# A change to a kernel

A Trainium2 kernel in raw Bass. Each change is traced through the code before it is run; then its result is given, and at the end why.

## The inputs

From the reference program:

~~~python
D_MODEL = 1024
BATCH = 1
SEQ = 256
DEPTH = 2
GRID_W = 64
HEAD_DIM = 128
ATTN_WIDTH = D_MODEL
N_HEADS = ATTN_WIDTH // HEAD_DIM
N_KV_HEADS = 2
GROUP = N_HEADS // N_KV_HEADS
KV_WIDTH = N_KV_HEADS * HEAD_DIM
Q_BLOCK = 128
ROPE_THETA = 10000.0
ROPE_HALF = HEAD_DIM // 2
POOL_WINDOWS = (2, 4, 8, 16)
N_POOL_GROUPS = 4
POOL_WIDTH = D_MODEL // 2
POOL_GROUP_DIM = POOL_WIDTH // N_POOL_GROUPS
IN_COLS = ATTN_WIDTH + 2 * KV_WIDTH + POOL_WIDTH + 2 * D_MODEL
N_PEER_HEADS = 8
PEER_QUERY_DIM = 512
SUBKEY_DIM = PEER_QUERY_DIM // 2
N_KEYS = 128
N_EXPERTS = N_KEYS * N_KEYS
PEER_TOPK = 16
TOKEN_BLOCK = 128
N_ADA = 6
EPS = 1e-6
CTX_LEN = 256
N_HEADS_2 = 16
HEAD_DIM_2 = D_MODEL // N_HEADS_2
D_FF = 2816
N_MIXERS = 2
NA_KH_MAX = 8
NA_KW = 16
NA_QC = 16
NA_KBW = 2 * NA_KW
CONV_W = 3
ROPE_BASE = 10000.0
N_MOD = 9
N_NA_LAYERS = (DEPTH + N_MIXERS - 1) // N_MIXERS
N_CONV_LAYERS = DEPTH // N_MIXERS
DN_ALPHA = (2.0 * DEPTH) ** 0.25
LN_EPS = 1e-6
def setup_inputs(seed=0):
    out = dict(first_inputs(seed))
    for name, value in second_inputs(seed + 1).items():
        if name != "x":
            out[name + "_2"] = value
    return out
def setup_inputs(seed=0):
    import zlib
    import numpy as np
    out = dict(_drawn_inputs(seed))
    spreads = {}
    factors = {'ada_b': 3.935,
     'norm_mix_w': 3.745,
     'q_norm_w': 8.0,
     'k_norm_w': 8.0,
     'pool_scale': 4.09,
     'norm_ffn_w': 2.795,
     'ctx_2': 200.0,
     'ada_b_2': 4.44,
     'na_rpb_2': 64.0,
     'c_ctx_2': 8.0}
    for name, (base, spread) in spreads.items():
        noise = np.random.default_rng([zlib.crc32(name.encode()), seed]).standard_normal(out[name].shape)
        drawn = base * np.exp(spread * noise) if base else spread * noise
        out[name] = jnp.asarray(drawn.astype(out[name].dtype))
    for name, factor in factors.items():
        out[name] = (out[name] * factor).astype(out[name].dtype)
    return out
~~~

## The kernel

This version passes the check below. Parts that the changes do not touch are left out, as marked.

~~~python
from collections import namedtuple
import numpy as np
import concourse.bass as bass
from concourse import mybir
from concourse.alu_op_type import AluOpType as ALU
F32 = mybir.dt.float32
F32R = mybir.dt.float32r
U32 = mybir.dt.uint32
ACT = mybir.ActivationFunctionType
AX = mybir.AxisListType
P = 128
D = 1024
KT = D // P
T = 256
TT = T // P
DEPTH = 2
GRID_W = 64
# ... lines 18 to 28 left out
NA_KW = 16
# ... lines 30 to 32 left out
ADA2_GATES = 6
ADA2_CHOICE = (0, 6)
ADA2_FIRST = (0, ADA2_CHOICE[0] + ADA2_GATES)
UNIT = 1024
HALF = UNIT // 2
Stage = namedtuple("Stage", "name units split source q s r g")
def plan():
    rows = []
    sources = {}
    placed = 0
    def add(name, units, split, groups=0, source=None, skip=0):
        nonlocal placed
        if source == "qkv_matrix" and source not in sources:
            sources[source] = placed
            placed += 24
        if source is None:
            sources[name] = placed
            placed += units
            rows.append((name, units, split, sources[name], groups))
        else:
            rows.append((name, units, split, sources[source] + skip, groups))
    add("ada1.0", 48, False)
    for l in range(DEPTH):
# ... lines 56 to 62 left out
        if l == 0:
            add("ada1.1", 48, False)
        if ADA2_CHOICE[l]:
            add(f"ada2_choice.{l}", KT * ADA2_CHOICE[l], False)
        add(f"ada2_gates.{l}", KT * ADA2_GATES, False)
# ... lines 68 to 79 left out
    for name, units, split, source, groups in rows:
        out[name] = Stage(name, units, split, source, q, s, r, g)
        q += units
        s += units * split
        r += units * (not split)
        g += groups
    return out, placed
# ... lines 87 to 111 left out
TABLES = [("ident", P), ("iota", P), ("cos1", T), ("sin1", T), ("swap1", P), ("inv_count", POOL_GROUPS * T),
# ... lines 113 to 131 left out
def build(nc, ctx, stream, columns, tables, x_in, ctx_in, rpb, out):
    stages, _ = plan()
# ... lines 134 to 136 left out
    def sb(name, shape, dt=F32):
        return ctx.enter_context(nc.sbuf_tensor(name, shape, dt))
    def sem(name):
        return ctx.enter_context(nc.semaphore(name))
    X = sb("X", [P, KT, T])
    XH = sb("XH", [P, KT, T], F32R)
    XL = sb("XL", [P, KT, T], F32R)
    raw = sb("raw", [P, 4, UNIT])
    wh = sb("wh", [P, 4, HALF], F32R)
    wl = sb("wl", [P, 4, HALF], F32R)
    AH = sb("AH", [P, 2, T], F32R)
    AL = sb("AL", [P, 2, T], F32R)
    AG = sb("AG", [P, 2, T])
    AP_ = sb("AP_", [P, 2, T])
    arena_at = -(-nc.sbuf_base // 32) * 32
    arena = sb("arena", [P, T * KEYS])
    def in_arena(name, shape, at, dt):
        return nc.alloc_sbuf_tensor_at(name, shape, dt, offset=arena_at + 4 * at)
    cols = sb("cols", [P, n_cols])
    ident = sb("ident", [P, P])
    iota = sb("iota", [P, P])
    mean_d = sb("mean_d", [P, P])
    head_pick = sb("head_pick", [P, 2 * QK_HEADS - 1])
    eps = sb("eps", [P, 1])
    cs = sb("cs", [P, 3, KT])
    cs2 = sb("cs2", [P, KT, 2])
    mod1 = sb("mod1", [P, DEPTH, 48])
    mod2 = sb("mod2", [P, DEPTH, 72, 2])
    mod2_flat = mod2[:, :, :, :].rearrange("p l n c -> p (l n c)")
    scale = sb("scale", [P, KT])
    coef = sb("coef", [P, 2, KT])
    view_coef = sb("view_coef", [P, 2, KT])
    routed = sb("routed", [P, 3, T])
# ... lines 170 to 176 stand in the diff
        return arena[:, at:at + n]
    def tiles(at, n, w=T):
        return arena[:, at:at + n * w].rearrange("p (n w) -> p n w", w=w)
    def spread(view, n):
        return view.unsqueeze(1).broadcast_to([P, n, view.shape[-1]])
    def column(name, k=0, n=1):
        at = col_at[name][0]
        return cols[:, at + k:at + k + n]
    gates = arena[:, :].rearrange("p (t j) -> p t j", j=KEYS)
    PROJ, SQ, QW, ROT, ROPED, RMS = 0, 8192, 10752, 13312, 15872, 18432
    POOLX = 18944
    VN, PR, PT = 20992, 21504, 22528
    TAB1 = 23552
    PAD, S2, S4, S8, S16, PM = 25216, 26304, 27392, 28208, 28752, 29024
    MODUL, ATTNO = 12288, 8192
    PADW = T + 16
    QUERY, SCORES, REPL, CAND, CREPL, EQ, PICK = 0, 8192, 12288, 14336, 16384, 18432, 20480
    VALS, IDXU, IDXF = 22528, 22784, 23040
    TOPV, TOPU, TOPA, TOPB, TMPU = 23296, 23424, 23552, 23680, 24192
    CHOICES = 24320
    def one_hots(k):
# ... lines 198 to 209 left out
    swap1 = A(TAB1 + 2 * T, P)
    inv_count = tiles(TAB1 + 2 * T + P, POOL_GROUPS)
    cos2, sin2 = A(TAB2, T), A(TAB2 + T, T)
    cos2_q, sin2_q = A(TAB2 + 2 * T, T), A(TAB2 + 3 * T, T)
    swap2 = A(TAB2 + 4 * T, P)
    mask = A(TAB2 + 4 * T + P, GRID_W)
    TURN_BANKS = (0, 1, 2, 3, 6)
    raw_ready = [sem(f"raw_ready{i}") for i in range(4)]
    hi_ready = sem("hi_ready")
    lo_ready = sem("lo_ready")
    halves_free = sem("halves_free")
    raw_used = sem("raw_used")
    group_free = sem("group_free")
    prepared = sem("prepared")
    x_loaded = sem("x_loaded")
    tables_loaded = sem("tables_loaded")
    bias_loaded = sem("bias_loaded")
    stored = sem("stored")
    constants_set = sem("constants_set")
    silu_ready = sem("silu_ready")
    rows_copied = sem("rows_copied")
# ... lines 231 to 236 stand in the diff
    rms_ready = sem("rms_ready")
    m_ready = sem("m_ready")
    xh_ready = sem("xh_ready")
    xl_ready = sem("xl_ready")
    centred = sem("centred")
    act_fn = sem("act_fn")
    ah_ready = sem("ah_ready")
    act_ready = sem("act_ready")
    dve_step = sem("dve_step")
    act_step = sem("act_step")
    space_free = sem("space_free")
    x_done = sem("x_done")
    head_squares = sem("head_squares")
    head_sums = sem("head_sums")
    head_rms = sem("head_rms")
    v_transposed = sem("v_transposed")
    v_ready = sem("v_ready")
    weighted = sem("weighted")
    swapped = sem("swapped")
    roped = sem("roped")
    gates_sig = sem("gates_sig")
# ... lines 258 to 287 left out
    BATCHES = T // BATCH
    ROUND = BATCHES // ADA2_GATES // 2 * 2
    REST = range(ROUND * ADA2_GATES, BATCHES)
    block = ctx.enter_context(nc.Block())
    def mod_places(name):
        return 0 if name.startswith("ada1") else 64
    ADA_STAGES = sum(name.startswith("ada") for name in stages)
# ... lines 295 to 300 left out
    def _(sp):
        seen = Seen()
        def released(unit):
            for st in stages.values():
                if st.q <= unit < st.q + st.units:
                    k = unit - st.q
                    return (lo_ready, 2 * (st.s + k) + 2) if st.split else (raw_used, st.r + k + 1)
        sp.dma_start(cols[:, :], columns).then_inc(prepared, 16)
        sp.dma_start(ident[:, :], tables[:, tab_at["ident"][0]:tab_at["ident"][0] + P]).then_inc(prepared, 16)
        sp.dma_start(iota[:, :], tables[:, tab_at["iota"][0]:tab_at["iota"][0] + P]).then_inc(prepared, 16)
        sp.dma_start(X[:, :, :], x_in).then_inc(x_loaded, 16)
        for st in stages.values():
            for k in range(4 if st.units >= 4 else st.units):
# ... lines 314 to 316 left out
                sp.dma_start(raw[:, q % 4, :], stream[st.source + k, :, :]).then_inc(raw_ready[q % 4], 16)
            rounds = (st.units - 4) // 4
            if rounds > 0:
                per = 8 if st.split else 4
                with sp.Fori(0, rounds) as i:
                    for b in range(4):
                        q = st.q + 4 + b
                        s, v = released(q - 4)
                        sp.wait_ge(s, v + per * i)
                        sp.dma_start(raw[:, q % 4:q % 4 + 1, :],
                                     stream[bass.ds(st.source + 4 + b + 4 * i, 1), :, :]
                                     .rearrange("a p n -> p a n")).then_inc(raw_ready[q % 4], 16)
            for k in range(4 + 4 * max(rounds, 0), st.units):
                q = st.q + k
                sp.wait_ge(*released(q - 4))
                sp.dma_start(raw[:, q % 4, :], stream[st.source + k, :, :]).then_inc(raw_ready[q % 4], 16)
        for k in range(0, KT, 2):
            sp.wait_ge(x_done, KT * DEPTH + k + 2)
            sp.dma_start(out[:, k:k + 2, :], X[:, k:k + 2, :]).then_inc(stored, 16)
        sp.wait_ge(stored, 16 * KT // 2)
    @block.gpsimd
    def _(pool):
# ... lines 339 to 345 stand in the diff
        picks = [0]
        read_by = [0]
        def pick_vectors(name, nv):
            st = stages[name]
            vectors = cs[:, 0, :].unsqueeze(2) if nv == 1 else cs2[:, :, :]
            zeros = spread(head_pick[:, 0:nv], KT)
            if read_by[0]:
                pool.wait_ge(raw_used, read_by[0])
            pool.memset(pick[:, :, :], 0.0).then_inc(picked, 1)
            pool.wait_ge(picked, picks[0] + 1)
            pool.tensor_copy(pick[:, :, nv:2 * nv], vectors).then_inc(picked, 1)
            with pool.Fori(1, st.units // KT) as i:
                pool.wait_ge(raw_used, st.r + KT * i)
                pool.tensor_copy(pick[:, :, bass.ds(nv * i, nv)], zeros).then_inc(picked, 1)
                pool.tensor_copy(pick[:, :, bass.ds(nv + nv * i, nv)], vectors).then_inc(picked, 1)
            picks[0] += 2 * (st.units // KT)
            read_by[0] = st.r + st.units
        for l in range(DEPTH):
            if l:
                pool.wait_ge(space_free, l)
            pool.dma_start(A(TAB1, 2 * T + P + POOL_GROUPS * T),
# ... lines 367 to 376 stand in the diff
        pool.dma_start(A(TAB2, 4 * T + P + GRID_W), tables[:, at2:at2 + 4 * T + P + GRID_W]).then_inc(tables_loaded, 16)
        for qb in range(TT):
            for r2 in range(2):
                row = 2 * qb + r2
                dst = arena[64 * r2:64 * r2 + 64, BIAS + qb * HEADS2 * T:BIAS + (qb + 1) * HEADS2 * T]
                pool.dma_start(dst.rearrange("p (h r) -> p h r", h=HEADS2),
                               rpb[:, :, (7 - row) * GRID_W:(7 - row + ROWS) * GRID_W]).then_inc(bias_loaded, 16)
        pool.wait_ge(xl_ready, made["ffn.0.0"])
        pool.tensor_scalar(tiles(CTX, KT), tiles(CTX, KT), ALPHA, None, ALU.mult).then_inc(view_ready, 1)
        for n, name in enumerate(("ffn.0.0.x", "qkv", "ffn.0.1", "ffn.1.0", "conv_in", "ffn.1.1")):
            pool.wait_ge(xl_ready, made[name])
            pool.wait_ge(view_coef_ready, n + 1)
            pool.tensor_tensor(X[:, :, :], X[:, :, :], spread(A(RMS2, T), KT), ALU.mult).then_inc(view_step, 1)
            pool.wait_ge(view_step, n + 1)
            for k in range(KT):
                factor, shift = view_coef[:, 0, k:k + 1], view_coef[:, 1, k:k + 1]
                pool.tensor_scalar(X[:, k, :], X[:, k, :], factor, shift, ALU.mult, ALU.add).then_inc(view_ready, 1)
    @block.scalar
    def _(act):
        seen = Seen()
        steps = Steps()
        raws = {}
        def hi(st, k, i=0, per=0):
            s, q = st.s + k, st.q + k
            for half in range(2):
                if half == 0:
                    act.wait_ge(raw_ready[q % 4], 16 * (q // 4 + 1) + 4 * per * i)
                n = 2 * s + half
                act.wait_ge(halves_free, n + 1 + 2 * per * i)
                act.activation(wh[:, n % 4, :], raw[:, q % 4, HALF * half:HALF * (half + 1)],
                               ACT.Copy).then_inc(hi_ready, 1)
        def group_done(st, k, i=0, per=0):
            act.wait_ge(halves_free, SLOTS + 2 * (st.s + k + 1) + 2 * per * i)
        def product(st, evacuate=None, a=0, b=None, then=None):
            b = st.units if b is None else b
            count = b - a - (b == st.units)
# ... lines 413 to 420 left out
            if rounds:
                with act.Fori(0, rounds) as i:
# ... lines 423 to 426 left out
            if b == st.units:
# ... lines 428 to 430 left out
        def to_arena(at, func=ACT.Copy, scale=1.0):
# ... lines 432 to 435 left out
        def pairs(st, nin, func, hooks=None, then=None):
# ... lines 437 to 440 left out
            def first(j, i, body):
# ... lines 442 to 453 left out
            for j in range(peeled):
                first(j, 0, 0)
# ... lines 456 to 460 left out
            with act.Fori(0, loops) as i:
                for b in range(peeled, peeled + body):
                    first(b, i, body)
                    fn(b, i, body)
                    last(b, i, body)
            for j in range(peeled + loops * body, count - 1):
                first(j, 0, 0)
                fn(j, 0, 0)
                last(j, 0, 0)
            fn(count - 1, 0, 0)
            last(count - 1, 0, 0)
            if then is not None:
                hi(then, 0)
        def operand(ks, source, shift=None, pair=first_pair):
            for k in ks:
                act.wait_ge(m_ready, seen("m_ready"))
                if shift is None:
                    act.activation(pair[0][:, k, :], source[:, k, :], ACT.Copy).then_inc(xh_ready, 1)
                else:
                    act.activation(pair[0][:, k, :], source[:, k, :], ACT.Identity, bias=shift(k)).then_inc(xh_ready, 1)
        def squares(view, sq, semaphore, name):
            for k in range(KT):
                if name is not None:
                    act.wait_ge(semaphore, seen(name))
                act.activation(A(sq + k * T, T), view[:, k, :], ACT.Square).then_inc(squares_ready, 1)
        def root(bank, dst):
# ... lines 487 to 500 stand in the diff
            for half in range(2):
                act.activation(rows[0:nv * n, HALF * half:HALF * (half + 1)],
                               banks[6 + half][0:nv * n, :], ACT.Copy).then_inc(rows_copied, 1)
            act.wait_ge(mod_turned, seen("mod_turned"))
            act.activation(dst.rearrange("p (b f v) -> p f b v", f=KT, v=nv),
                           banks[4][:, 0:nv * n * KT].rearrange("p (f b v) -> p f b v", f=KT, v=nv),
                           ACT.Copy).then_inc(mod_copied, 1)
        def blocks_of(first, n):
            return mod2_flat[:, 2 * KT * first:2 * KT * (first + n)]
        rms = A(RMS, T)
        modul = tiles(MODUL, KT)
        ada("ada1.0", 1, mod1[:, 0, :])
        hi(stages["w_in.0"], 0)
        act.wait_ge(x_loaded, 16)
        for l in range(DEPTH):
            squares(X, SQ, *((x_done, "x_done") if l else (None, None)))
            root(banks[6][:, 0:T], rms)
            operand(range(KT), modul, lambda k: mod1[:, l, k:k + 1])
            st = stages[f"w_in.{l}"]
            product(st, to_arena(PROJ), 0, 12)
            act.wait_ge(group_free, 2 + st.g + QK_HEADS)
# ... lines 522 to 524 left out
            act.activation(A(VN, 512), banks[7][:, :], ACT.Copy).then_inc(v_ready, 1)
# ... lines 526 to 543 left out
            for h in range(HEADS):
# ... lines 545 to 548 left out
                act.activation(A(PT + (h % 2) * 512, 512), banks[2 + h % 2][:, :], ACT.Copy).then_inc(pt_copied, 1)
# ... lines 550 to 552 left out
                act.activation(XH[:, h, :], banks[6 + h % 2][:, 0:T], ACT.Copy).then_inc(xh_ready, 1)
# ... lines 554 to 558 left out
            for k in range(1, st.units):
# ... lines 560 to 570 left out
            for c in range(4):
                for tt in range(TT):
                    if tt == 0:
                        act.wait_ge(route_scores, seen("route_scores"))
                    else:
                        act.wait_ge(raw_used, stages[f"sub_keys.{l}"].r + c + 1)
                    act.activation(A(SCORES + tt * LISTS * KEYS + c * 512, 512), banks[6 + tt][:, :],
                                   ACT.Copy).then_inc(route_evacuated, 1)
            if l == 0:
                ada("ada1.1", 1, mod1[:, 1, :])
            if ADA2_CHOICE[l]:
                ada(f"ada2_choice.{l}", 2, blocks_of(ADA2_FIRST[l], ADA2_CHOICE[l]))
            for tt in range(TT):
                act.wait_ge(top_shifted, seen("top_shifted"))
                w = A(CHOICES + 384 * tt + 256, P)
                act.activation(w, w, ACT.Exp).then_inc(top_exp, 1)
            first = l * BATCHES
            def lows(k, i=0):
                act.wait_ge(hot_step, first + k + 1 + ROUND * i)
                _, unweighted, _, low = one_hots(k)
                for b in range(BATCH):
                    t = BATCH * (k + ROUND * i) + b
                    last = act.activation(low[:, b * P:(b + 1) * P], unweighted[:, b * P:(b + 1) * P], ACT.Copy,
                                          scale=routed[:, 2, bass.ds(t, 1)])
                last.then_inc(low_ready, 1)
            def spread_gates(k, i=0):
                act.wait_ge(onehots_free, 2 + first + k + 1 + ROUND * i)
                act.activation(arena[:, bass.ds((k + ROUND * i) * BATCH * KEYS, BATCH * KEYS)], banks[k % 2][:, :],
                               ACT.Copy).then_inc(gate_banks_free, 1)
            with act.Fori(0, ADA2_GATES) as i:
                for k in range(ROUND):
                    lows(k, i)
                    if k:
                        spread_gates(k - 1, i)
                spread_gates(ROUND - 1, i)
# ... lines 606 to 612 stand in the diff
        def shift_of(l, base, side):
            return lambda k: mod2[:, l, base + k:base + k + 1, side]
        shift = lambda k: coef[:, 1, k:k + 1]
        def stream_root(bank, updates):
            if updates:
                act.wait_ge(view_ready, 1 + KT * updates)
            root(bank, rms)
        def layer_norm(updates):
            seen("stat_ready")
            squares(X, ZSQ, centred, "centred")
            stream_root(banks[7][:, 0:T], updates)
        operand(range(KT), modul, shift_of(0, 0, 1))
        hooks = {0: lambda: squares(X, ZSQ, x_done, "x_done"), 4: lambda: stream_root(banks[6][:, 0:T], 0)}
        for n in range(4):
            hooks[6 + n] = lambda n=n: operand((2 * n, 2 * n + 1), modul, shift_of(0, 0, 0), second_pair)
        pairs(stages["ffn.0.0"], 2, ACT.Silu, hooks, then=stages["ffn.0.0.x"])
        def context_squares():
            seen("stat_ready")
            squares(ctx_tiles, ZSQ, centred, "centred")
        hooks = {1: context_squares, 4: lambda: stream_root(banks[7][:, 0:T], 1)}
        for n in range(4):
            hooks[8 + n] = lambda n=n: operand((2 * n, 2 * n + 1), modul, shift)
        pairs(stages["ffn.0.0.x"], 2, ACT.Silu, hooks, then=stages["kv_ctx"])
        st = stages["kv_ctx"]
# ... lines 637 to 646 left out
        product(st, keep, 15, 16, then=stages["qkv"])
        def values(kts):
            for kt in kts:
                for c in range(2):
                    act.wait_ge(v_transposed, seen("v_transposed"))
                    act.activation(A(VNAT + kt * D + c * 512, 512), banks[6 + c][:, :], ACT.Copy).then_inc(v_ready, 1)
        st = stages["qkv"]
        product(st, to_arena(QT), 0, 4)
        values((2, 3))
        product(st, to_arena(QT), 4, 24, then=stages["na_o"])
# ... lines 657 to 669 left out
        for h in range(HEADS2):
            hh = DEPTH * HEADS + h
            for half in range(2):
# ... lines 673 to 675 left out
                act.activation(A(PT2 + (h % 2) * 1024 + half * 512, 512), banks[2 + half][:, :],
                               ACT.Copy).then_inc(pt_copied, 1)
            if h % 2 == 0 and h:
                act.wait_ge(pv_done, hh)
                k = h // 2 - 1
                act.activation(XH[:, k, :], banks[6 + k % 2][:, 0:T], ACT.Copy).then_inc(xh_ready, 1)
# ... lines 682 to 684 left out
        act.activation(XH[:, KT - 1, :], banks[6 + (KT - 1) % 2][:, 0:T], ACT.Copy).then_inc(xh_ready, 1)
# ... lines 686 to 706 left out
    def _(dve):
# ... lines 708 to 715 left out
        def lo(st, k, i=0, per=0):
            s, q = st.s + k, st.q + k
            for half in range(2):
                n = 2 * s + half
                dve.wait_ge(hi_ready, n + 1 + 2 * per * i)
                tt_op(wl[:, n % 4, :], raw[:, q % 4, HALF * half:HALF * (half + 1)], wh[:, n % 4, :].bitcast(F32),
                      SUB).then_inc(lo_ready, 1)
        def group_done(st, k, i=0, per=0):
            dve.wait_ge(halves_free, SLOTS + 2 * (st.s + k + 1) + 2 * per * i)
        def product(st, evacuate=None, a=0, b=None, then=None):
            b = st.units if b is None else b
            count = b - a - (b == st.units)
# ... lines 728 to 735 left out
            if rounds:
                with dve.Fori(0, rounds) as i:
# ... lines 738 to 741 left out
            if b == st.units:
# ... lines 743 to 750 left out
        def pairs(st, nin, combine, hooks=None, then=None):
# ... lines 752 to 755 left out
            def first(j, i, body):
# ... lines 757 to 777 left out
            for j in range(peeled):
                first(j, 0, 0)
# ... lines 780 to 784 left out
            with dve.Fori(0, loops) as i:
                for b in range(peeled, peeled + body):
                    first(b, i, body)
                    middle(b, i, body)
                    last(b, i, body)
            for j in range(peeled + loops * body, count - 1):
                first(j, 0, 0)
# ... lines 792 to 808 left out
        def scaled(ks, src, dst, factor, over=None):
            for k in ks:
                if over is None:
                    ins = dve.tensor_scalar(dst[:, k, :], src[:, k, :], factor(k), None, MUL)
                else:
                    ins = dve.scalar_tensor_tensor(dst[:, k, :], src[:, k, :], factor(k), over, MUL, MUL)
                ins.then_inc(m_ready, 1)
        def operand(src, dst, factor, shift, over=None, pair=first_pair):
            scaled((0, 1), src, dst, factor, over)
            for k in range(KT):
                rest((k,), dst, shift, pair)
                if k + 2 < KT:
                    scaled((k + 2,), src, dst, factor, over)
# ... lines 822 to 825 left out
        def scale_plus_one(dst, src, weight=None):
            step(dve.tensor_scalar(dst, src, 1.0, None, ADD))
            settle()
            if weight is not None:
                step(tt_op(dst, dst, weight, MUL))
                settle()
        def add_bias(l, which, copied):
            dve.wait_ge(mod_copied, copied)
# ... lines 834 to 849 left out
        for l in range(DEPTH):
# ... lines 851 to 943 left out
            dve.wait_ge(raw_used, stages[f"pool_mix.{l}"].r + 1)
# ... lines 945 to 951 left out
            for k in range(1, po.units):
# ... lines 953 to 976 left out
            for tt in range(TT):
# ... lines 978 to 1032 left out
                for side, top, dst in ((0, TOPA, RI), (1, TOPB, RJ)):
# ... lines 1034 to 1039 left out
                    step(dve.reduce_sum(A(dst, P), tiles(PICK, P, TOPK), AX.X))
# ... lines 1041 to 1063 left out
            first = l * BATCHES
            with dve.Fori(0, BATCHES // 2) as i:
                for k in range(2):
                    t = BATCH * k + 2 * BATCH * i
                    hot_j, unweighted, high, _ = one_hots(k)
                    dve.wait_ge(onehots_free, first + k + 1 + 2 * i)
# ... lines 1070 to 1073 left out
                    dve.wait_ge(hot_step, first + k + 1 + 2 * i)
# ... lines 1075 to 1084 left out
            dve.sem_inc(space_free, 1)
# ... lines 1086 to 1162 left out
        st = stages["kv_ctx"]
# ... lines 1164 to 1176 left out
        st = stages["qkv"]
        dve.wait_ge(bias_loaded, 16 * TT * 2)
        both = A(BIAS, TT * HEADS2 * T).rearrange("p (n c) -> p n c", c=GRID_W)
# ... lines 1180 to 1251 left out
        st = stages["conv_in"]
# ... lines 1253 to 1285 left out
    def _(pe):
        seen = Seen()
        acts = [0]
        pe.sem_inc(halves_free, SLOTS)
        pe.sem_inc(onehots_free, 2)
        pe.sem_inc(group_free, 2)
        pe.sem_inc(gate_banks_free, 2)
# ... lines 1293 to 1296 left out
        def tile(st, k, i, per, out, pair):
            awaited = st.name in made and k == 0 and per == 0
            for half in range(2):
                n = 2 * (st.s + k) + half
                pe.wait_ge(lo_ready, n + 1 + 2 * per * i)
                for kk in range(4):
                    kt = 4 * half + kk
                    if awaited:
                        pe.wait_ge(xl_ready, made[st.name] - KT + kt + 1)
                    last = three(out, n, P * kk, P * (kk + 1), pair[0][:, kt, :], pair[1][:, kt, :], kt == 0,
                                 kt == KT - 1)
                last.then_inc(halves_free, 1)
        def product(st, a=0, b=None, pair=first_pair):
            b = st.units if b is None else b
# ... lines 1311 to 1317 left out
            if rounds:
                with pe.Fori(0, rounds) as i:
# ... lines 1320 to 1323 left out
        def outer(st, k, i, per, moving_h, moving_l, first, final):
            for half in range(2):
                n = 2 * (st.s + k) + half
                pe.wait_ge(lo_ready, n + 1 + 2 * per * i)
                for kk in range(4):
                    o = 4 * half + kk
                    last = three(banks[o // 2][:, (o % 2) * T:(o % 2 + 1) * T], n, P * kk, P * (kk + 1), moving_h,
                                 moving_l, first and o % 2 == 0, final and o % 2 == 1, True)
                last.then_inc(halves_free, 1)
        def pairs(st, nin, hooks=None, pair=first_pair, before_acc=None):
# ... lines 1334 to 1337 left out
            def first(j, i, body):
# ... lines 1339 to 1347 left out
            first(-1, 0, 0)
# ... lines 1349 to 1351 left out
            for j in range(peeled):
                first(j, 0, 0)
                if j == 0 and before_acc is not None:
                    before_acc()
                last(j, 0, 0, start=j == 0)
                if j in hooks:
                    hooks[j]()
            loops = (count - 1 - peeled) // body
            with pe.Fori(0, loops) as i:
                for b in range(peeled, peeled + body):
                    first(b, i, body)
                    last(b, i, body)
            for j in range(peeled + loops * body, count - 1):
                first(j, 0, 0)
                last(j, 0, 0)
            last(count - 1, 0, 0, final=True)
            acts[0] += count
        def finish_acc():
            pe.drain().then_inc(acc_done, 1)
        def column_mean(view, bank, semaphore, name):
            for k in range(KT):
                pe.wait_ge(semaphore, seen(name))
                last = pe.matmul(bank[:, 0:T], mean_d[:, :], view[:, k, :], start=k == 0, stop=k == KT - 1)
            last.then_inc(stat_ready, 1)
        def mean_square(sq, bank):
# ... lines 1377 to 1382 stand in the diff
            if kt == 0 and halves[0] == 0:
                pe.wait_ge(picked, 2 * (blocks[0] + 1) + 2 * i)
            if halves[0] == 0:
                pe.wait_ge(raw_ready[q % 4], 16 * (q // 4 + 1) + 32 * i)
            for half in halves:
                matmul = pe.matmul(banks[6 + half][0:n_rows, :], pick[:, kt, nv:nv + n_rows],
                                   raw[:, q % 4, HALF * half:HALF * (half + 1)],
                                   start=first and kt == 0, stop=last and kt == KT - 1)
# ... lines 1391 to 1423 stand in the diff
            st = stages[f"w_in.{l}"]
            product(st, 0, 14)
            pe.wait_ge(group_free, 2 + st.g + 12)
            for g in range(KV_HEADS):
                for kt in range(TT):
                    last = pe.transpose(banks[7][:, (g * 2 + kt) * P:(g * 2 + kt + 1) * P],
                                        A(PROJ + (10 + g) * T + kt * P, P), ident[:, :])
            last.then_inc(v_transposed, 1)
            pe.wait_ge(head_squares, l + 1)
            for h in range(QK_HEADS):
                last = pe.matmul(banks[6][0:QK_HEADS, 0:T], head_pick[:, QK_HEADS - 1 - h:2 * QK_HEADS - 1 - h],
                                 A(SQ + h * T, T), start=h == 0, stop=h == QK_HEADS - 1)
            last.then_inc(head_sums, 1)
            product(st, 14, 16)
            pe.wait_ge(weighted, 2 * (l + 1))
            for c in range(5):
                if c == 4:
                    product(st, 16, 17)
                    pe.wait_ge(head_rms, l + 1)
                pe.matmul(banks[TURN_BANKS[c]][:, :], swap1, A(QW + 512 * c, 512), start=True,
                          stop=True).then_inc(swapped, 1)
            product(st, 17, 20)
            pe.wait_ge(head_inverse, l + 1)
            for c in range(5):
                pe.wait_ge(turned_used, 5 * l + c + 1)
                for h in (2 * c, 2 * c + 1):
                    last = pe.matmul(banks[TURN_BANKS[c]][:, (h % 2) * T:(h % 2 + 1) * T],
                                     ident[0:QK_HEADS, h:h + 1].broadcast_to([QK_HEADS, P]),
# ... lines 1452 to 1460 left out
            def turn_probs(h):
# ... lines 1462 to 1465 left out
                for qb in range(TT):
                    for kt in range(TT):
                        last = pe.transpose(banks[2 + h % 2][:, kt * T + qb * P:kt * T + (qb + 1) * P],
                                            A(PR + (h % 2) * 512 + qb * T + kt * P, P), ident[:, :])
# ... lines 1470 to 1476 left out
            for h in range(HEADS):
# ... lines 1478 to 1485 left out
                for kt in range(TT):
                    last = pe.matmul(banks[6 + h % 2][:, 0:T], A(VN + (h // 4) * T + kt * P, P),
                                     A(PT + (h % 2) * 512 + kt * T, T), start=kt == 0, stop=kt == TT - 1)
# ... lines 1489 to 1492 left out
            pe.wait_ge(raw_ready[pm.q % 4], 16 * (pm.q // 4 + 1))
            pe.wait_ge(pool_ready, l + 1)
            for g in range(POOL_GROUPS):
                last = pe.matmul(banks[g // 2][:, (g % 2) * T:(g % 2 + 1) * T], raw[:, pm.q % 4, g * P:(g + 1) * P],
                                 A(PM + g * T, T), start=True, stop=True)
            last.then_inc(raw_used, 1)
# ... lines 1499 to 1501 left out
            for k in range(POOL_GROUPS):
                outer(st, k, 0, 0, pool_pair[0][:, k, :], pool_pair[1][:, k, :], k == 0, k == POOL_GROUPS - 1)
            finish_acc()
            product(stages[f"w_out.{l}"])
            mean_square(SQ, banks[6])
            product(stages[f"query.{l}"])
            st = stages[f"sub_keys.{l}"]
            pe.wait_ge(group_free, 2 + stages[f"query.{l}"].g + 32)
            for c in range(4):
                q = st.q + c
                pe.wait_ge(raw_ready[q % 4], 16 * (q // 4 + 1))
                for tt in range(TT):
                    if c:
                        pe.wait_ge(route_evacuated, 8 * l + 2 * (c - 1) + tt + 1)
                    for n in range(4):
                        for dt in range(2):
                            last = pe.matmul(banks[6 + tt][:, n * P:(n + 1) * P],
                                             A(QUERY + (2 * (4 * c + n) + dt) * T + tt * P, P),
                                             raw[:, q % 4, (2 * n + dt) * P:(2 * n + dt + 1) * P],
                                             start=dt == 0, stop=dt == 1)
# ... lines 1522 to 1530 stand in the diff
                    last = pe.transpose(banks[(5, 2)[tt]][:, n * P:(n + 1) * P], A(CHOICES + 384 * tt + n * P, P),
                                        ident[:, :])
                last.then_inc(choices_turned, 1)
            st = stages[f"ada2_gates.{l}"]
            first = l * BATCHES
            rows_free()
            def spread_choices(k, i=0):
                hot_j, _, high, low = one_hots(k)
                pe.wait_ge(gate_banks_free, first + k + 1 + ROUND * i)
                pe.wait_ge(onehots_ready, first + k + 1 + ROUND * i)
                pe.wait_ge(low_ready, first + k + 1 + ROUND * i)
                for b in range(BATCH):
                    at = slice(b * P, (b + 1) * P)
                    pe.matmul(banks[k % 2][:, at], high[:, at], hot_j[:, at], start=True, stop=False)
                    last = pe.matmul(banks[k % 2][:, at], low[:, at], hot_j[:, at], start=False, stop=True)
                last.then_inc(onehots_free, 1)
            def round_of_batches(i, **ends):
                for k in range(ROUND):
                    spread_choices(k, i)
                    for n in range(2 * KT * k // ROUND, 2 * KT * (k + 1) // ROUND):
                        rows_times(st, 2, n // 2, (n % 2,), i, **ends)
            round_of_batches(0, first=True)
            with pe.Fori(1, ADA2_GATES - 1) as i:
                round_of_batches(i)
            round_of_batches(ADA2_GATES - 1, last=True)
            for k in REST:
                spread_choices(k)
            turn(st, 2)
            pe.wait_ge(mod_copied, ada_stages[0])
# ... lines 1560 to 1571 left out
        st = stages["kv_ctx"]
# ... lines 1573 to 1577 left out
        def values(kts):
            for kt in kts:
                src = VT if kt < 2 else VTC
                for c in range(2):
                    if kt != 2:
                        pe.wait_ge(v_ready, 2 + 2 * ((kt + 2) % 4 - 1) + c + 1)
                    for f in range(4):
                        last = pe.transpose(banks[6 + c][:, f * P:(f + 1) * P],
                                            A(src + (4 * c + f) * T + (kt % 2) * P, P), ident[:, :])
# ... lines 1587 to 1596 left out
        st = stages["qkv"]
# ... lines 1598 to 1620 left out
        def turn_probs2(h):
            hh = DEPTH * HEADS + h
            pe.wait_ge(probs_ready, 2 * hh + 2)
            for half in range(2):
                if h:
                    pe.wait_ge(pt_copied, 2 * 8 + 2 * (h - 1) + half + 1)
                for kt in (2 * half, 2 * half + 1):
                    for qb in range(TT):
                        last = pe.transpose(banks[2 + half][:, (kt % 2) * T + qb * P:(kt % 2) * T + (qb + 1) * P],
                                            A(PR2 + (h % 2) * 1024 + qb * 512 + kt * P, P), ident[:, :])
# ... lines 1631 to 1635 left out
        for h in range(HEADS2):
# ... lines 1637 to 1643 left out
            for kt in range(4):
                if kt % 2 == 0:
                    pe.wait_ge(pt_copied, 2 * 8 + 2 * h + kt // 2 + 1)
                last = pe.matmul(banks[6 + (h // 2) % 2][part, 0:T], A(VNAT + kt * D + h * HEAD_DIM2, HEAD_DIM2),
                                 A(PT2 + (h % 2) * 1024 + kt * T, T), start=kt == 0, stop=kt == 3)
# ... lines 1649 to 1670 left out
def shape_tables():
# ... lines 1672 to 1676 left out
    put("ident", np.eye(P, dtype=np.float32))
    put("iota", np.arange(P, dtype=np.float32)[None])
    t = np.arange(T)
    row, col = (t // GRID_W).astype(np.float32), (t % GRID_W).astype(np.float32)
    def rope(prefix, head, inv):
# ... lines 1682 to 1685 left out
        ang = np.where(half[:, None] == 0, row[None], col[None]).astype(freq.dtype) * freq[:, None]
# ... lines 1687 to 1702 left out
    first = np.clip(qc - NA_KW // 2, 0, GRID_W - NA_KW)
    ok = (kc >= first) & (kc < first + NA_KW)
    put("mask", np.tile(np.where(ok, 0.0, MASKED), (2, 1)))
    return out
def tile_units(w):
    n = w.shape[1] // P
    return w.reshape(KT, P, n, P).transpose(2, 1, 0, 3).reshape(n, P, UNIT)
def row_units(w):
    return w.reshape(KT, P, -1, UNIT).transpose(2, 0, 1, 3).reshape(-1, P, UNIT)
def fill_stream(i):
    stages, placed = plan()
    stream = np.empty((placed, P, UNIT), np.float32)
    def put(name, units):
        at = stages[name].source
        stream[at:at + len(units)] = units
    for l in range(DEPTH):
        put(f"ada1.{l}", row_units(i["ada_w"][l]))
        put(f"w_in.{l}", tile_units(i["w_in"][l]))
        put(f"attn_o.{l}", tile_units(i["w_attn_o"][l]))
        mix = np.zeros((1, P, UNIT), np.float32)
        mix[0, :, :POOL_GROUPS * P] = i["pool_mix_w"][l].transpose(1, 0, 2).reshape(P, -1)
        put(f"pool_mix.{l}", mix)
        put(f"pool_o.{l}", i["w_pool_o"][l].reshape(POOL_GROUPS, P, UNIT))
        put(f"w_out.{l}", tile_units(i["w_out"][l]))
        put(f"query.{l}", tile_units(i["w_query"][l]))
        put(f"sub_keys.{l}", i["sub_keys"][l].reshape(4, 4, KEYS, 2, P).transpose(0, 4, 1, 3, 2).reshape(4, P, UNIT))
        at = stages[f"experts.{l}"].source
        u = i["expert_u"][l].reshape(KEYS, KEYS, KT, P).transpose(1, 3, 2, 0).reshape(KEYS, P, UNIT)
        v = i["expert_v"][l].reshape(KEYS, KEYS, UNIT).transpose(1, 0, 2)
# ... lines 1732 to 1734 left out
        for k in range(2):
# ... lines 1736 to 1738 left out
            first = np.where(f == 0, 0, 3 * f - 1)
            stream[at + first] = w[:FF_TILES]
            stream[at + first + 1] = w[FF_TILES:]
            stream[at + np.where(f == FF_TILES - 1, 3 * FF_TILES - 1, 3 * f + 4)] = \
                i["ffn_w_out_2"][l, k].reshape(FF_TILES, P, UNIT)
    ada2 = np.concatenate([row_units(i["ada_w_2"][l]) for l in range(DEPTH)])
    for l in range(DEPTH):
        first = KT * ADA2_FIRST[l]
        middle, end = first + KT * ADA2_CHOICE[l], first + KT * (ADA2_CHOICE[l] + ADA2_GATES)
        if middle > first:
            put(f"ada2_choice.{l}", ada2[first:middle])
        put(f"ada2_gates.{l}", ada2[middle:end])
# ... lines 1751 to 1781 left out
def skewed_bias(rpb):
# ... lines 1783 to 1785 left out
    rows = [padded[:, :, GRID_W - 1 - qc:2 * GRID_W - 1 - qc] for qc in range(GRID_W)]
    return np.stack(rows).reshape(GRID_W, HEADS2, RPB_H * GRID_W)
# ... lines 1788 to 1804 left out
~~~

## The check

Each version is built for the chip and then run in the instruction-level simulator with its race detector on. The run must end, and the outputs must be finite and agree with the reference within bounds. A version can fail by a data race, a semaphore race, a deadlock, NaN or inf, wrong values, a read of memory that it has not written, or a refusal by the build. The simulator fills memory that was never written with NaN and refuses most reads of bytes that still belong to an earlier tile.

## Change 1, to the kernel above

~~~diff
--- before.py
+++ after.py
@@ -170,7 +170,10 @@
     weight_hi = sb("weight_hi", [P, T], F32R)
     MOST_ROWS = 2 * max(ADA2_GATES, *ADA2_CHOICE)
     pick = sb("pick", [P, KT, 2 + MOST_ROWS])
-    rows = sb("rows", [MOST_ROWS, UNIT])
+    rows = sb("rows", [P, UNIT])
+    GROUPS, GROUP = 4, 32
+    vectors = sb("vectors", [P, KT, GROUP])
+    BLOCK = KT * P // GROUPS
     small = sb("small", [P, 64])
     banks = [ctx.enter_context(nc.psum_tensor(f"bank{i}", [P, 512], F32)) for i in range(8)]
     def A(at, n):
@@ -231,6 +234,9 @@
     picked = sem("picked")
     mod_turned = sem("mod_turned")
     mod_copied = sem("mod_copied")
+    block_copied = sem("block_copied")
+    block_turned = sem("block_turned")
+    block_placed = sem("block_placed")
     mod_ready = sem("mod_ready")
     squares_ready = sem("squares_ready")
     stat_ready = sem("stat_ready")
@@ -339,7 +345,8 @@
         pool.memset(mean_d[:, :], 1.0 / D).then_inc(constants_set, 1)
         pool.memset(eps[:, :], EPS).then_inc(constants_set, 1)
         pool.memset(head_pick[:, :], 0.0).then_inc(constants_set, 1)
-        pool.wait_ge(constants_set, 3)
+        pool.memset(vectors[:, :, :], 0.0).then_inc(constants_set, 1)
+        pool.wait_ge(constants_set, 4)
         pool.memset(head_pick[:, QK_HEADS - 1:QK_HEADS], 1.0 / HEAD_DIM).then_inc(constants_set, 1)
         at1, _ = tab_at["cos1"]
         at2, _ = tab_at["cos2"]
@@ -367,10 +374,6 @@
                            tables[:, at1:at1 + 2 * T + P + POOL_GROUPS * T]).then_inc(tables_loaded, 16)
             if l == 0:
                 pool.wait_ge(silu_ready, 1)
-                pick_vectors("ada1.0", 1)
-                pick_vectors("ada1.1", 1)
-            if ADA2_CHOICE[l]:
-                pick_vectors(f"ada2_choice.{l}", 2)
             pick_vectors(f"ada2_gates.{l}", 2)
         pool.wait_ge(space_free, DEPTH)
         pool.dma_start(tiles(CTX, KT), ctx_in).then_inc(tables_loaded, 16)
@@ -487,14 +490,40 @@
             act.wait_ge(stat_ready, seen("stat_ready"))
             act.activation(dst, bank, ACT.Sqrt, bias=eps[:, 0:1]).then_inc(rms_ready, 1)
         act.wait_ge(prepared, 48)
-        act.wait_ge(constants_set, 4)
+        act.wait_ge(constants_set, 5)
         for k, name in enumerate(("c", "c_2", "c_ctx")):
             last = act.activation(cs[:, k, :], column(name, 0, KT), ACT.Silu)
         last.then_inc(act_step, steps.one())
         act.wait_ge(act_step, steps.n)
+        act.activation(vectors[:, :, 0], cs[:, 1, :], ACT.Copy)
+        act.activation(vectors[:, :, 1], cs[:, 2, :], ACT.Copy)
+        act.activation(vectors[:, :, 2], cs[:, 0, :], ACT.Copy)
         act.activation(cs2[:, :, 0], cs[:, 1, :], ACT.Copy)
         act.activation(cs2[:, :, 1], cs[:, 2, :], ACT.Copy).then_inc(silu_ready, 1)
+        turned_blocks = [0]
         def ada(name, nv, dst):
+            st = stages[name]
+            n = st.units // KT
+            row = 0 if nv == 2 else 2
+            def place(b):
+                act.wait_ge(block_turned, turned_blocks[0] + b + 1)
+                turned = banks[4 + b % 2][:, 0:2 * P].rearrange("p (f g r) -> p g f r", f=2, g=GROUPS)
+                placed = act.activation(dst[:, KT * nv * b:KT * nv * (b + 1)]
+                                        .rearrange("p (g f v) -> p g f v", f=2, v=nv),
+                                        turned[:, :, :, row:row + nv], ACT.Copy)
+                placed.then_inc(block_placed, 1)
+                return placed
+            for b in range(n):
+                act.wait_ge(raw_used, st.r + KT * (b + 1))
+                act.activation(rows[:, (b % 2) * BLOCK:(b % 2 + 1) * BLOCK], banks[6 + b % 2][:, 0:BLOCK],
+                               ACT.Copy).then_inc(block_copied, 1)
+                if b:
+                    place(b - 1)
+            place(n - 1)
+            turned_blocks[0] += n
+            act.wait_ge(block_placed, turned_blocks[0])
+            act.sem_inc(mod_copied, 1)
+        def ada_rows(name, nv, dst):
             st = stages[name]
             n = st.units // KT
             act.wait_ge(raw_used, st.r + st.units)
@@ -606,7 +635,7 @@
             for k in REST:
                 lows(k)
                 spread_gates(k)
-            ada(f"ada2_gates.{l}", 2, blocks_of(ADA2_FIRST[l] + ADA2_CHOICE[l], ADA2_GATES))
+            ada_rows(f"ada2_gates.{l}", 2, blocks_of(ADA2_FIRST[l] + ADA2_CHOICE[l], ADA2_GATES))
             hi(stages[f"experts.{l}"], 0)
             pairs(stages[f"experts.{l}"], 1, ACT.Gelu, then=stages["ffn.0.0" if l else "w_in.1"])
         ctx_tiles, modul, rms = tiles(CTX, KT), tiles(TMP, KT), A(RMS2, T)
@@ -1377,6 +1406,38 @@
             column_mean(tiles(sq, KT), bank, squares_ready, "squares_ready")
         blocks = [0]
         ada_stages = [0]
+        row_stages = [0]
+        turned_blocks = [0]
+        def turn_block(b):
+            n = turned_blocks[0] + b
+            pe.wait_ge(block_copied, n + 1)
+            if n >= 2:
+                pe.wait_ge(block_placed, n - 1)
+            for f in range(2):
+                last = pe.transpose(banks[4 + b % 2][:, f * P:(f + 1) * P],
+                                    rows[:, (b % 2) * BLOCK + f * P:(b % 2) * BLOCK + (f + 1) * P], ident[:, :])
+            last.then_inc(block_turned, 1)
+        def ada(name):
+            st = stages[name]
+            n = st.units // KT
+            if ada_stages[0]:
+                pe.wait_ge(mod_copied, ada_stages[0])
+            for b in range(n):
+                if turned_blocks[0] + b >= 2:
+                    pe.wait_ge(block_copied, turned_blocks[0] + b - 1)
+                for kt in range(KT):
+                    q = st.q + KT * b + kt
+                    pe.wait_ge(raw_ready[q % 4], 16 * (q // 4 + 1))
+                    for g in range(GROUPS):
+                        matmul = pe.matmul(banks[6 + b % 2][GROUP * g:GROUP * (g + 1), 0:BLOCK], vectors[:, kt, :],
+                                           raw[:, q % 4, BLOCK * g:BLOCK * (g + 1)], start=kt == 0, stop=kt == KT - 1,
+                                           tile_position=(0, GROUP * g))
+                    matmul.then_inc(raw_used, 1)
+                    if b and kt == 1:
+                        turn_block(b - 1)
+            turn_block(n - 1)
+            turned_blocks[0] += n
+            ada_stages[0] += 1
         def rows_times(st, nv, kt, halves=(0, 1), i=0, first=False, last=False):
             q = st.q + kt
             n_rows = nv * st.units // KT
@@ -1391,33 +1452,23 @@
             if halves[-1] == 1:
                 matmul.then_inc(raw_used, 1)
         def rows_free():
-            if ada_stages[0]:
-                pe.wait_ge(rows_copied, 2 * ada_stages[0])
+            pe.wait_ge(mod_copied, ada_stages[0])
+            if row_stages[0]:
+                pe.wait_ge(rows_copied, 2 * row_stages[0])
         def turn(st, nv):
             n_rows = nv * st.units // KT
             blocks[0] += st.units // KT
             ada_stages[0] += 1
-            pe.wait_ge(rows_copied, 2 * ada_stages[0])
+            row_stages[0] += 1
+            pe.wait_ge(rows_copied, 2 * row_stages[0])
             if ada_stages[0] > 1:
                 pe.wait_ge(mod_copied, ada_stages[0] - 1)
             for f in range(KT):
                 last = pe.matmul(banks[4][:, f * n_rows:(f + 1) * n_rows], rows[0:n_rows, f * P:(f + 1) * P],
                                  ident[0:n_rows, 0:n_rows], start=True, stop=True)
             last.then_inc(mod_turned, 1)
-        def ada(name, nv):
-            st = stages[name]
-            n = st.units // KT
-            rows_free()
-            for kt in range(KT):
-                rows_times(st, nv, kt, first=True)
-            with pe.Fori(1, n - 1) as i:
-                for kt in range(KT):
-                    rows_times(st, nv, kt, i=i)
-            for kt in range(KT):
-                rows_times(st, nv, kt, i=n - 1, last=True)
-            turn(st, nv)
         pe.wait_ge(silu_ready, 1)
-        ada("ada1.0", 1)
+        ada("ada1.0")
         pe.wait_ge(mod_copied, ada_stages[0])
         for l in range(DEPTH):
             mean_square(SQ, banks[6])
@@ -1522,9 +1573,9 @@
                     last.then_inc(route_scores if tt == 0 else raw_used, 1)
             pe.wait_ge(route_evacuated, 8 * (l + 1))
             if l == 0:
-                ada("ada1.1", 1)
+                ada("ada1.1")
             if ADA2_CHOICE[l]:
-                ada(f"ada2_choice.{l}", 2)
+                ada(f"ada2_choice.{l}")
             for tt in range(TT):
                 pe.wait_ge(choices_ready, seen("choices_ready"))
                 for n in range(3):
~~~

### Trace

1. Hunks in order.
- Allocation: `rows` becomes `[P, UNIT]`, `vectors` `[P, KT, 32]` is added, and `BLOCK` = 256.
- Semaphores: `block_copied`, `block_turned` and `block_placed` are added.
- Pool: a memset of `vectors`, a wait on `constants_set` of 4, and the `pick_vectors` calls for `ada1.*` and `ada2_choice` removed.
- ACT: the wait becomes 5, three copies go into `vectors`, a new `ada` uses banks 4 to 7, and the old body becomes `ada_rows`.
- PE: new `turn_block` and `ada`, changed `rows_free` and `turn`, and changed calls.

2. Space. `rows` grows only in partitions, and its bytes were already reserved on all 128. `vectors` adds 8*32*4 = 1024 bytes.
- The first ten `sb` buffers without the arena (X, XH, XL, raw, wh, wl and the four A tiles) take 65536, and `arena` 131072. Together that is 196608.
- ident, iota and mean_d take 1536. head_pick through view_coef take about 1940, taking QK_HEADS as 10.
- routed takes 3072, weight_hi 1024, pick 448, rows 4096, small 256 and vectors 1024.
- The total is about 210000 against about 212,800, leaving roughly 2800 for `cols` and padding.
- The width `n_cols` is left out. The two modulation biases (96 + 144) and three vectors (24) make 264 columns, or 1056 bytes; the rest would have to exceed about 450 columns. This looks comfortable but is not provable from the print.

3. Constants. Pool issues four memsets, waits for 4, then writes the head_pick column, which makes 5. ACT waits for 5, so all five have landed before ACT writes `vectors[:, :, 0]`. PE's `pe.wait_ge(silu_ready, 1)` follows the last ACT copy. ACT is strict FIFO by the Trainium skill's TensorE page, and the increment sits on the last of the five copies. Columns 3 to 31 are zero by memset, so the 32-column stationary operand is fully written.

4. Are the matmuls legal? Stationary `vectors[:, kt, :]` has K=128 and M=32; moving is 256 fp32 columns; output is partitions 32g to 32g+31, with `tile_position=(0, GROUP * g)`. The skill's TensorE page asks for a column tile equal to the output's start partition at 0/32/64/96, which holds. Four groups start at kt=0 in one bank. Could group 1's start wipe group 0's bits? The PSUM page puts the zero region at bank × written quadrants, and each group has its own quadrant, so no. All four share row tile 0, so the row-tile collision does not arise. Whether the builder has further demands on `tile_position` is not printed.

5. Values. `row_units` gives unit 8b+kt columns 1024b to 1024b+1023. Group g holds columns 256g to 256g+255. The transpose of half f puts column 256g+128f+p at partition p, free index 128f+32g+r. ACT views that as `(f g r) -> p g f r` and writes `(g f v)`, so the block index is 2g+f, the right order of eight. `row` is 2 for `nv`=1, where `vectors` holds `cs[:, 0]` (c); for `nv`=2 rows 0 and 1 hold c_2 and c_ctx, matching `cs2`. All 128 partitions of `rows` are written before the transpose.

6. Loop of `ada1.0`, six blocks.
- b=0: PE fills bank 6 with no wait; raw_used reaches r+8; ACT copies to rows 0:256, block_copied=1.
- b=1: PE fills bank 7; after kt=1, turn_block(0) waits for 1 and writes bank 4, block_turned=1. At raw_used r+16 ACT copies to rows 256:512, then place(0) waits block_turned 1.
- b=2: PE waits block_copied 1 and refills bank 6, which block 0's copy has left. turn_block(1) waits for 2 and writes bank 5. ACT's copy reuses rows 0:256 after place(0), hence after the transpose that read it.
- b=3: turn_block(2) has n=2, waits block_placed 1 and writes bank 4 after place(0).
- b=5: PE waits block_copied 4; turn_block(4) waits block_placed 3. Finally turn_block(5) waits block_copied 6 and block_placed 4.
ACT's copy b needs only PE through block b, whose waits need copies up to b-1 and places up to b-3, all earlier on ACT. There is no cycle.

7. Release of raw: `matmul.then_inc(raw_used, 1)` is on the fourth group. By the TensorE page MATMULs complete in program order, so SP may refill. One increment per unit matches `st.r + k + 1`.

8. `ada1.1`: PE has turned 6 blocks. Block 0 waits block_copied 5; banks 6 and 7 last held scores, and `pe.wait_ge(route_evacuated, 8 * (l + 1))` closes that. Banks 4 and 5: the query product's use, if any, ends at `group_free ... + 32`, already awaited.

9. Bank 5 is new to this stage, and PE next writes `banks[(5, 2)[tt]]` after only `choices_ready`. Could that overtake place(5), which reads bank 5? PE itself has no `mod_copied` wait here. However, ACT runs `act.wait_ge(block_placed, turned_blocks[0])` before the Exp on `CHOICES + 384 * tt + 256`. That in-place Exp output is the n=2 block which PE transposes. The DVE lines signalling `choices_ready` are left out; since the transposed weights are that Exp's bytes, the signal has to come after `top_exp`. The chain place(5), block_placed, Exp, top_exp, choices_ready, PE therefore orders it. At l=1 the same chain covers `ada2_choice.1`.

10. `mod_copied` is now an `act.sem_inc`, a sequencer instruction that could fire early. The preceding wait on block_placed, which every place increments at completion, holds it back. The totals 1 to 5 keep the stage order.

11. Gates. `rows_free` waits mod_copied 2 at l=0, so banks 6/7 and `rows` are released. `turn` waits rows_copied 2, then 4; ACT adds 2 per `ada_rows`. `mod_turned` is counted only there on both sides. At l=1, `ada` waits mod_copied 3, and ACT's rewrite of `rows` follows its own mod_turned wait.

12. `pick`. Only gates call it now: picked goes 1, 2, then +2 per block, ending at 12. PE's `2 * (blocks[0] + 1) + 2 * i` has blocks 0 then 6, since only `turn` advances it. Pool's second memset waits `read_by[0]`, the end of gates.0. The local `vectors` in `pick_vectors` shadows the buffer only inside that function.

13. Weighing. No printed line leads to a failure. The riskiest access is PE's choice transpose into bank 5 while ACT may still place block 5; ACT's `block_placed` wait ahead of the Exp closes it. What remains is the unseen `cols` width and the builder's view of `tile_position`. The forecast is a pass.

Verdict before the run: it passes the check (chance of passing: 79 in 100).

### Result

The version passed the check. It also gave the right result on a Trainium2 chip.

## Why change 1 passed

A near version failed with a data race:

~~~text
PsumBankConflict: PSUM bank conflict (core 0): PE WRITE(bank4) and the earlier Activation READ(bank4) both use PSUM bank 4, partitions 0-31, and nothing orders them: the earlier instruction is Activation instruction #11 and engine PE is only synchronized with Activation instructions through #10.
Prior Instruction I-1538 : ACT Activation wait:S[block_turned]>=1 out=[dt.float32@mod1_set:[[96, 128], [1, 8]]] in=[dt.float32@bank4_set+2:[[512, 128], [32, 4], [128, 2]], 0, 1, 0] func=ActivationFunctionType.Copy  update:S[block_placed]++1
[cut]
~~~

From that version to this one:

~~~diff
--- before.py
+++ after.py
@@ -508,5 +508,5 @@
             def place(b):
                 act.wait_ge(block_turned, turned_blocks[0] + b + 1)
-                turned = banks[4][:, (b % 2) * T:(b % 2 + 1) * T].rearrange("p (f g r) -> p g f r", f=2, g=GROUPS)
+                turned = banks[4 + b % 2][:, 0:2 * P].rearrange("p (f g r) -> p g f r", f=2, g=GROUPS)
                 placed = act.activation(dst[:, KT * nv * b:KT * nv * (b + 1)]
                                         .rearrange("p (g f v) -> p g f v", f=2, v=nv),
@@ -1415,5 +1415,5 @@
                 pe.wait_ge(block_placed, n - 1)
             for f in range(2):
-                last = pe.transpose(banks[4][:, (b % 2) * T + f * P:(b % 2) * T + (f + 1) * P],
+                last = pe.transpose(banks[4 + b % 2][:, f * P:(f + 1) * P],
                                     rows[:, (b % 2) * BLOCK + f * P:(b % 2) * BLOCK + (f + 1) * P], ident[:, :])
             last.then_inc(block_turned, 1)
~~~

The easiest place to break is the overlap of PE's `turn_block(b)` with ACT's `place(b - 1)`. PE's `pe.wait_ge(block_placed, n - 1)`, issued from `n >= 2` on, covers ACT's reads through block b-2, and place(b-1) may still be reading. The bank choice `banks[4 + b % 2]` on both engines keeps this right: neighbouring blocks use banks 4 and 5, and the last reader of the bank being rewritten is place(b-2), the one awaited.

The near version kept both parities in `banks[4]`, in halves `(b % 2) * T`, under the same wait. Its message fits: the ACT read waits `S[block_turned]>=1` and increments `block_placed`, so it is place(0). PE is synchronized only through Activation instruction #10, which by count is the copy of block 1 that turn_block(1) awaits through `block_copied`. The PE write is therefore in turn_block(1), where `if n >= 2` skips the `block_placed` wait; turn_block(2) would already have awaited place(0). The message does not number the write.

The deciding rule is in the Trainium skill's PSUM page and in the message: two engines conflict per bank and quadrant, even at disjoint columns. For the remaining hand-over, `act.wait_ge(block_placed, turned_blocks[0])` stands before `act.sem_inc(mod_copied, 1)` and before the later Exp.

The trace in hindsight. The forecast was right. Step 6 decided it: turn_block(1) "writes bank 5", and turn_block(2) returns to bank 4 only after place(0); its waits recount correctly through block_copied 6 and block_placed 4.

Two wordings are false. Step 6, "PE fills bank 6 with no wait": each unit waits on `raw_ready[q % 4]`; the block_copied wait is absent. Step 12, "ending at 12": that is the total after `ada2_gates.0`; after `ada2_gates.1` it is 24. Step 10's "`mod_copied` is now an `act.sem_inc`" is too wide: it holds for the three `ada` stages, while `ada_rows` still raises it on its last activation.

Step 13 ranked the choice transpose riskiest, while the near version broke at the step 6 hand-over. Step 2 left `n_cols` open, step 4 the builder's view of `tile_position`; the result settles both. Step 8's "if any" and step 9's `choices_ready` order rested on left-out lines.

To carry over. When a PSUM hand-over is double-buffered and the writer waits only for the reader of two blocks back, check that the two buffers lie in different banks (or different quadrants), since halves of one bank still conflict.
